# A change to a kernel

A Trainium2 kernel in Tile for eight cores. Each change is traced through the code before it is run; then its result is given, and at the end why.

## The inputs

From the reference program:

~~~python
D_MODEL = 1024
BATCH = 1
SEQ = 1024
DEPTH = 1
N_MIXERS = 4
GROUP_WIDTH = D_MODEL // N_MIXERS
N_HEADS = 4
HEAD_DIM = GROUP_WIDTH // N_HEADS
CHUNK = 64
CONV_WIDTH = 4
GLA_RANK = 16
GLA_TAU = 16.0
ROPE_BASE = 10000.0
N_GROUPS = 4
EXPERTS_PER_GROUP = 4
N_EXPERTS = N_GROUPS * EXPERTS_PER_GROUP
TOP_K = 2
D_EXPERT = D_MODEL // 2
ALPHA = (2 * DEPTH) ** 0.25
BETA = (8 * DEPTH) ** -0.25
LN_EPS = 1e-5
NORM_EPS = 1e-6
W = GROUP_WIDTH
IN_SPLITS = (W, W, W, W, W, W, W, W, N_HEADS, N_HEADS, W, W, W, W, GLA_RANK, W, W, W, W)
IN_DIM = 16 * W + 2 * N_HEADS + GLA_RANK
kernel_name = "hybrid_parallel_mixer_moe_block"
_first_inputs = setup_float32
_narrow_inputs = setup_float32
~~~

The reference program's inputs, by name, type and shape, before any split over the cores:

~~~text
x: bfloat16 [1, 1024, 1024]
c: bfloat16 [1, 1024]
ada_w: bfloat16 [1, 1024, 6144]
ada_b: bfloat16 [1, 6144]
w_in: bfloat16 [1, 1024, 4120]
mlstm_conv: bfloat16 [1, 4, 512]
mlstm_gate_b: bfloat16 [1, 8]
gla_w2: bfloat16 [1, 16, 256]
gla_b2: bfloat16 [1, 256]
hgrn_lb: bfloat16 [1, 256]
ret_norm: bfloat16 [1, 256]
mlstm_norm: bfloat16 [1, 256]
gla_norm: bfloat16 [1, 256]
hgrn_norm: bfloat16 [1, 256]
w_out: bfloat16 [1, 1024, 1024]
ln1_g: bfloat16 [1, 1024]
ln1_b: bfloat16 [1, 1024]
router_w: bfloat16 [1024, 16]
router_b: bfloat16 [16]
exp_w1: bfloat16 [1, 16, 1024, 512]
exp_w3: bfloat16 [1, 16, 1024, 512]
exp_w2: bfloat16 [1, 16, 512, 1024]
ln2_g: bfloat16 [1, 1024]
ln2_b: bfloat16 [1, 1024]
~~~

## The kernel

This version passes the check below. Parts that the changes do not touch are left out, as marked.

~~~python
import numpy as np
import ml_dtypes
import concourse.bass as bass
from concourse import mybir
from concourse.kernels.custom_comms.mesh import tile_mesh_allgather_device, tile_mesh_alltoall_device, tile_mesh_einops_device
BF = mybir.dt.bfloat16
F32 = mybir.dt.float32
U16 = mybir.dt.uint16
OP = mybir.AluOpType
AF = mybir.ActivationFunctionType
AX = mybir.AxisListType
G8 = [list(range(8))]
ALPHA = 2.0 ** 0.25
ALL = ("core_a", "core_b", "hbm")
HEAD = ("core_a", "core_b")
def input_shard_spec():
    return {
        "ada_w": (None, None, ALL),
        "ada_b": (None, ALL),
        "gla_w2": (None, None, HEAD),
        "gla_b2": (None, HEAD),
        "ret_norm": (None, HEAD),
# ... lines 23 to 29 left out
BAT = [(0, 4), (4, 6), (6, 8), (8, 10), (10, 11)]
def _tables():
# ... lines 32 to 37 left out
    t["maskb"] = np.tile(m, (1, 4))
# ... lines 39 to 68 left out
    c4 = np.tile(c, (4, 1))
    s4 = np.tile(s, (4, 1))
# ... lines 71 to 87 left out
    t["i11"] = np.tile(np.arange(11), (128, 1)).astype(np.float32)
    t["islot"] = np.tile(np.arange(1408), (128, 1)).astype(np.int16)
    t["bavg"] = np.stack([(p[:, None] // w == p[None, :] // w) / w for w in (2, 4, 8)], 1).astype(np.float32)
    om = np.zeros((128, 5, 11), np.float32)
    of = np.zeros((128, 5), np.float32)
    for b, (b0, b1) in enumerate(BAT):
        w = 8 // (b1 - b0)
        om[p, b, b0 + p % 8 // w] = w
        of[:, b] = p % w
    t["own"] = np.concatenate([om.reshape(128, 55), of], 1)
    sel = np.zeros((8, 15, 128), np.float32)
    for c in range(8):
        sel[c, 7 + c] = 1
    i_ = 0
    for nb in (4, 2, 1):
        for c in range(nb):
            sel[(p % (8 // nb)) * nb + c, i_, p] = 1
            i_ += 1
    t["sel"] = sel.astype(bf)
    t["per"] = per
    pk = {}
    pk["ident"] = t.pop("ident")
    pk["rk"] = np.concatenate([np.concatenate([t["cs"][r % 2].reshape(128, 1024), t["dret"][r // 2], np.pad(t["qret"][r], ((0, 64), (0, 0)))], 1)[None] for r in range(8)])
    pk["cb"] = np.concatenate([t["perm"], t["blk"], t["cenm"], t["tri"], t["alid"].reshape(128, 256), t["maskb"].view(bf)], 1)
    pk["fr"] = np.concatenate([t["per"], t["wret"][np.arange(8) // 2]], 2)
    pk["fc"] = np.concatenate([t["cm"], t["bavg"].reshape(128, 384).astype(np.float32), t["i11"], t["own"]], 1)
    pk["sel"] = t["sel"]
    pk["islot"] = t["islot"]
    t = pk
    return t
def kernel(tc, ins, outs):
# ... lines 119 to 123 left out
    V, S, P, T = nc.vector, nc.scalar, nc.gpsimd, nc.tensor
    tb = {k: nc.inline_tensor(v, name="tb_" + k) for k, v in _tables().items()}
    def act(o, i, f, bias=None, scale=None):
        kw = {}
        if bias is not None:
            kw["bias"] = bias
        if scale is not None:
            kw["scale"] = scale
        return S.activation(o, i, f, **kw)
    def mm(o, l, r, start, stop, sk=False):
        return T.matmul(o, l, r, start=start, stop=stop, skip_group_check=sk)
    def after(a, b):
        tc.add_manual_dep(a.ins, b.ins.name, mybir.DependencyInfo(mybir.DependencyClass.NoSync, mybir.DependencyReason.DATA), reason="engine order")
    def tables(name, *prev):
        t = S.preload_act_table_set(name)
        for p_ in prev:
            after(t, p_)
        return t
    from contextlib import ExitStack
    top = ExitStack()
    with top:
        cst = top.enter_context(tc.sbuf_pool(name="cst", bufs=1))
        ps = top.enter_context(tc.psum_pool(name="ps", bufs=1))
        def pst(name, shape=(128, 512), dt=F32, tag="ps", bufs=4):
            return ps.tile(list(shape), dt, name=name, tag=tag, bufs=bufs)
        def load(name, shape, dt, src, eng=None, pool=None):
            x = (pool or cst).tile(list(shape), dt, name=name)
            (eng or nc.sync).dma_start(out=x[:], in_=src)
            return x
        ident = cst.tile([128, 128], BF, name="ident")
        modc = cst.tile([128, 48], F32, name="modc")
        WO = cst.tile([128, 8, 1024], BF, name="WO", tag="WO", bufs=1)
        W13 = cst.tile([128, 8, 16, 2, 64], BF, name="W13")
        RW = cst.tile([128, 8, 16], BF, name="RW")
        rbt = cst.tile([128, 16], BF, name="rbt")
        xres = cst.tile([128, 1024], BF, name="xres")
        yT = [cst.tile([128, 8, 64], BF, name="yT%d" % a) for a in range(2)]
        yR = [cst.tile([128, 8, 64], BF, name="yR%d" % a) for a in range(2)]
        with tc.sbuf_pool(name="mx", bufs=1) as mx:
            c8 = load("c8", (8, 128), BF, ins["c"][0].rearrange("(k p) -> k p", k=8), pool=mx)
            nc.sync.dma_start(out=ident[:], in_=tb["ident"][:, :])
            ada = mx.tile([128, 8, 768], BF, name="ada", tag="ada")
# ... lines 166 to 168 left out
            xs = mx.tile([128, 4, 1024], BF, name="xs", tag="xs")
            xv = ins["x"][0, bass.ds(half * 512, 512), :].rearrange("(n p) d -> p n d", p=128)
            nc.sync.dma_start(out=xs[:], in_=xv)
            xh = mx.tile([4, 1024], BF, name="xh")
# ... lines 173 to 175 left out
            cwt = mx.tile([128, 4], BF, name="cwt")
            wl = mx.tile([128, 8, 96], BF, name="wl")
# ... lines 178 to 182 left out
            gbt = mx.tile([96, 1], BF, name="gbt")
            nc.gpsimd.dma_start(out=gbt[32:33, :], in_=ins["mlstm_gate_b"][0:1, bass.ds(head, 1)])
            nc.gpsimd.dma_start(out=gbt[64:65, :], in_=ins["mlstm_gate_b"][0:1, bass.ds(head + 4, 1)])
            colb = mx.tile([128, 4], BF, name="colb")
# ... lines 187 to 190 left out
            OFF = [0, 256, 1024, 1280, 512, 1536, 768, 1792, 2056, 3096, 2312, 3352, 2568, 3608, 2824, 3864]
            wi = cst.tile([128, 8, 16, 64], BF, name="wi", tag="wiw2", bufs=1)
            nc.sync.dma_start(out=wl[:, :, 0:16], in_=win[:, :, 3080:3096])
            lnr = cst.tile([8, 4, 128], BF, name="lnr")
            sel = load("sel", (8, 15, 128), BF, tb["sel"][:, :, :])
            rk = mx.tile([128, 2048], BF, name="rk")
            cb = cst.tile([128, 1280], BF, name="cb")
            fc = cst.tile([128, 967], F32, name="fc")
# ... lines 199 to 209 left out
            cm, bavg, i11 = fc[:, 0:512], fc[:, 512:896].rearrange("p (a f) -> p a f", a=3), fc[:, 896:907]
# ... lines 211 to 225 left out
            islot = cst.tile([128, 1408], mybir.dt.int16, name="islot")
            nc.sync.dma_start(out=islot[:], in_=tb["islot"][:, :])
            nc.sync.dma_start(out=rbt[:], in_=ins["router_b"][:].partition_broadcast(128))
            z8 = mx.tile([128, 32], F32, name="z8")
            V.memset(z8[:], 1.0)
            V.memset(z8[:].rearrange("p (c t) -> p c t", t=8)[:, :, 0:1], 0.0)
            rmask = mx.tile([128, 512], BF, name="rmask")
            V.memset(rmask[:], 1.0)
            V.memset(rmask[:].rearrange("p (c t) -> p c t", t=16)[:, :, 0:1], 0.0)
            one1 = cst.tile([1, 128], BF, name="one1")
            V.memset(one1[:], 1.0)
            nones = cst.tile([1, 128], F32, name="nones")
            V.memset(nones[:], -1.0)
            onef = cst.tile([1, 1], F32, name="onef")
            V.memset(onef[:], 1.0)
            zrow = cst.tile([1, 512], BF, name="zrow")
            V.memset(zrow[:], 0.0)
            epsn = cst.tile([128, 1], F32, name="epsn")
            V.memset(epsn[:], 1e-6)
            epsl = cst.tile([128, 1], F32, name="epsl")
            V.memset(epsl[:], 1e-5)
            ones64 = mx.tile([128, 64], BF, name="ones64")
            V.memset(ones64[:], 1.0)
            th = mx.tile([8, 128], F32, name="th")
            ld6 = tables("natural_log_exp_and_others", act(th[:], c8[:], AF.Tanh, scale=0.5))
            cd = mx.tile([8, 128], F32, name="cd")
            V.scalar_tensor_tensor(cd[:], th[:], 1.0, c8[:], OP.add, OP.mult)
            cdb = mx.tile([8, 128], BF, name="cdb")
# ... lines 254 to 256 left out
            condT = mx.tile([128, 8], BF, name="condT")
# ... lines 258 to 263 left out
            mod6 = mx.tile([128, 6], F32, name="mod6")
            V.tensor_copy(mod6[:], pm[:])
            tile_mesh_allgather_device(tc, modc[:].rearrange("p (r j) -> p r j", r=8), mod6[:], "R p f -> S p R f", replica_groups=G8)
            sc1p = mx.tile([128, 8], F32, name="sc1p")
            V.tensor_scalar(sc1p[:], modc[:, 8:16], 1.0, None, OP.add)
            xT = mx.tile([128, 8, 512], BF, name="xT")
# ... lines 270 to 286 left out
            hh = mx.tile([128, 8, 3], F32, name="hh")
            V.tensor_tensor(hh[:], pth[:, :, 0:3], sc1p[:].unsqueeze(2).to_broadcast([128, 8, 3]), OP.mult)
            V.tensor_tensor(hh[:], hh[:], modc[:, 0:8].unsqueeze(2).to_broadcast([128, 8, 3]), OP.add)
            hhb = mx.tile([128, 8, 3], BF, name="hhb")
            V.tensor_scalar(hhb[:], hh[:], per[:, 0:1], None, OP.mult)
            onesq = cst.tile([128, 128], F32, name="onesq")
            V.memset(onesq[:], 1.0)
            onesb = cst.tile([128, 128], BF, name="onesb")
            V.memset(onesb[:], 1.0)
            cols = mx.tile([128, 4], F32, name="cols")
# ... lines 297 to 299 left out
            gb = mx.tile([96, 1], F32, name="gb")
            V.tensor_copy(gb[32:33, :], gbt[32:33, :])
            V.tensor_copy(gb[64:65, :], gbt[64:65, :])
            cwf = mx.tile([128, 4], F32, name="cwf")
            V.tensor_copy(cwf[:], cwt[:])
            dgs = mx.tile([128, 4, 128], BF, name="dgs")
            for k in range(4):
                V.tensor_scalar(dgs[:, k, :], ident[:], cwf[:, k:k + 1], None, OP.mult)
            def proj(name, s0, **kw):
                p_ = pst(name, **kw)
                for k in range(8):
                    mm(p_[:], wi[:, k, s0:s0 + 2, :], hT[:, k, :], k == 0, k == 7)
                return p_
# ... lines 313 to 315 left out
            lrb = mx.tile([16, 512], BF, name="lrb")
            V.tensor_copy(lrb[:], plr[0:16, :])
            irow = mx.tile([1, 512], F32, name="irow")
            act(irow[:], plr[32:33, :], AF.Identity, bias=gb[32:33, :])
            frow = mx.tile([1, 512], F32, name="frow")
            act(frow[:], plr[64:65, :], AF.Identity, bias=gb[64:65, :])
            fa = mx.tile([1, 512], F32, name="fa")
# ... lines 323 to 333 left out
            M0 = mx.tile([1, 512], F32, name="M0", tag="M0")
            V.tensor_tensor_scan(M0[:], arow[:], arow[:], -1e30, OP.max, OP.max)
            mex = mx.tile([128, 8], F32, name="mex")
            V.memset(mex[:], 0.0)
            V.scalar_tensor_tensor(mex[0:1, 0:1], M0[:, 511:512], 0.0, Brow[:, 511:512], OP.max, OP.add)
            mrc = mx.tile([128, 8, 8], F32, name="mrc")
            tile_mesh_allgather_device(tc, mrc[:], mex[:], "R p f -> S p R f", replica_groups=G8)
            minr = mx.tile([1, 1], F32, name="minr")
# ... lines 342 to 346 left out
            lnf = cst.tile([8, 6, 128], BF, name="lnf")
            V.tensor_copy(lnf[:, 0:4, :], lnr[:])
            identf = cst.tile([128, 128], F32, name="identf")
# ... lines 350 to 354 left out
            g1r = cst.tile([128, 1024], BF, name="g1r")
            for hf in range(2):
                pb = pst("pb", tag="pf", bufs=1)
                for q in range(4):
                    mm(pb[:, 128 * q:128 * q + 128], sel[:, 7 + 4 * hf + q, :], lnf[:, 5, :], True, True, True)
                act(g1r[:, 512 * hf:512 * hf + 512], pb[:], AF.Copy)
            g2r = cst.tile([128, 1024], BF, name="g2r")
            for hf in range(2):
                pb = pst("pb", tag="pf", bufs=1)
                for q in range(4):
                    mm(pb[:, 128 * q:128 * q + 128], sel[:, 7 + 4 * hf + q, :], lnf[:, 4, :], True, True, True)
                act(g2r[:, 512 * hf:512 * hf + 512], pb[:], AF.Copy)
            pz = pst("pz", (64, 512))
            mm(pz[:], gw2[:], lrb[:], True, True)
            Z = mx.tile([128, 512], F32, name="Z", tag="tA")
# ... lines 370 to 372 left out
            kB = mx.tile([128, 512], F32, name="kB")
            V.tensor_copy(kB[0:64, :], pKB[0:64, :])
            za = mx.tile([128, 512], F32, name="za", tag="tB")
# ... lines 376 to 382 left out
            lf = mx.tile([128, 512], F32, name="lf", tag="tC")
            V.scalar_tensor_tensor(lf[:], Z[:], 0.0, zl[:], OP.min, OP.subtract)
            ka = mx.tile([128, 512], F32, name="ka", tag="tmp", bufs=2)
# ... lines 386 to 388 left out
            Gc = mx.tile([128, 512], F32, name="Gc")
            V.tensor_tensor_scan(Gc[:], rmask[:], lf[:], 0.0, OP.mult, OP.add)
            G3 = Gc[:].rearrange("p (c t) -> p c t", t=16)
            E2 = mx.tile([128, 512], F32, name="E2", tag="tB")
            V.tensor_tensor(E2[:].rearrange("p (c t) -> p c t", t=16), G3[:, :, 15:16].to_broadcast([128, 32, 16]), G3, OP.subtract)
            E1 = mx.tile([128, 512], F32, name="E1", tag="tA")
            V.tensor_tensor(E1[:].rearrange("p (c t) -> p c t", t=16), G3, G3[:, :, 7:8].to_broadcast([128, 32, 16]), OP.subtract)
            ge = mx.tile([128, 32], F32, name="ge")
            V.tensor_copy(ge[:], G3[:, :, 15:16].rearrange("p c t -> p (c t)"))
            ac = mx.tile([128, 32], F32, name="ac")
            act(ac[:], ge[:], AF.Exp)
            az = mx.tile([128, 32], F32, name="az")
            V.tensor_tensor(az[:], ac[:], z8[:], OP.mult)
            gcum = mx.tile([128, 32], F32, name="gcum")
            V.tensor_tensor_scan(gcum[:], rmask[:, 1:2].to_broadcast([128, 32]), ge[:], 0.0, OP.mult, OP.add)
            V.tensor_tensor(gcum[:], gcum[:], ge[:], OP.subtract)
            dcs = mx.tile([128, 32], F32, name="dcs")
            act(dcs[:], gcum[:], AF.Exp)
            ex = {}
            for nm, src, sc, bi in (("kt", E2, None, None), ("qp", E1, None, per[:, 1:2]), ("kp", E1, -1.0, None), ("qt", Gc, None, per[:, 1:2])):
                e_ = mx.tile([128, 512], F32, name="exqp", tag="tC") if nm == "qp" else src
                act(e_[:], src[:], AF.Exp, bias=bi, scale=sc)
                ex[nm] = e_
            Kt = mx.tile([128, 512], BF, name="Kt")
            V.tensor_tensor(Kt[:], kB[:], ex["kt"][:], OP.mult)
            pQB = proj("pQB", 8)
            qB = mx.tile([128, 512], F32, name="qB")
            act(qB[0:64, :], pQB[0:64, :], AF.Copy)
            tq = mx.tile([128, 512], F32, name="tq", tag="tmp", bufs=2)
# ... lines 418 to 421 left out
            Qp = mx.tile([128, 512], BF, name="Qp")
            V.tensor_tensor(Qp[:], qB[:], ex["qp"][:], OP.mult)
            Kp = mx.tile([128, 512], BF, name="Kp")
            V.tensor_tensor(Kp[:], kB[:], ex["kp"][:], OP.mult)
            Qt = mx.tile([128, 512], BF, name="Qt")
            P.tensor_tensor(Qt[:], qB[:], ex["qt"][:], OP.mult)
            Qi = mx.tile([128, 512], BF, name="Qi")
# ... lines 429 to 432 left out
            rb_ = mx.tile([128, 512], BF, name="rb_", tag="Pm", bufs=2)
# ... lines 434 to 436 left out
            r1 = mx.tile([128, 512], BF, name="r1", tag="Pr", bufs=2)
            V.tensor_tensor(r1[:], rb_[:], cs[:, 0, :], OP.mult)
            r2 = mx.tile([128, 512], BF, name="r2", tag="Pr", bufs=2)
            V.tensor_tensor(r2[:], prr[:], cs[:, 1, :], OP.mult)
            QA = mx.tile([128, 512], BF, name="QA")
            KA = mx.tile([128, 512], BF, name="KA")
# ... lines 443 to 448 left out
            xe = mx.tile([128, 515], BF, name="xe")
            V.tensor_copy(xe[:, 0:3], pMh[:])
            act(xe[:, 3:515], pM[:], AF.Copy)
            Vt = mx.tile([128, 4, 4, 64], BF, name="Vt")
# ... lines 453 to 461 left out
            tcv = mx.tile([128, 512], F32, name="tcv", tag="tmp", bufs=2)
# ... lines 463 to 468 left out
            tga = mx.tile([128, 512], F32, name="tga", tag="tmp", bufs=2)
# ... lines 470 to 472 left out
            gA = mx.tile([128, 512], BF, name="gA")
# ... lines 474 to 476 left out
            tgb = mx.tile([128, 512], F32, name="tgb", tag="tmp", bufs=2)
# ... lines 478 to 480 left out
            gB = mx.tile([128, 512], BF, name="gB")
            after(V.scalar_tensor_tensor(gB[0:64, :], tgb[0:64, :], 1.0, pGB[0:64, :], OP.add, OP.mult), minr_)
            V.tensor_scalar(gB[64:128, :], tgb[64:128, :], 0.5, 0.5, OP.mult, OP.add)
            W2 = cst.tile([128, 8, 1024], BF, name="W2", tag="wiw2", bufs=1)
            nc.sync.dma_start(out=W2[:], in_=ins["exp_w2"][0].rearrange("(a b) f d -> (b f) a d", b=2))
            gAc = mx.tile([128, 512], BF, name="gAc")
            V.tensor_scalar(gAc[0:64, :], gA[0:64, :], cols[0:64, 1:2], None, OP.mult)
            V.tensor_scalar(gAc[64:128, :], rmask[64:128, :], 0.0, cols[64:128, 1:2], OP.mult, OP.add)
            gBc = mx.tile([128, 512], BF, name="gBc")
# ... lines 490 to 495 left out
            for q in range(2):
# ... lines 497 to 500 left out
                PB = mx.tile([128, 512], BF, name="PB%d" % q, tag="PB%d" % q, bufs=1)
# ... lines 502 to 506 left out
            VB = mx.tile([128, 4, 2, 64, 8], BF, name="VB", tag="ada")
            Sb = mx.tile([128, 33, 64], BF, name="Sb", tag="xs")
            vbm = mx.tile([128, 8], BF, name="vbm")
            V.tensor_copy(vbm[:], maskb[:, 15:128:16])
            vbm2 = mx.tile([128, 8], BF, name="vbm2")
            V.tensor_copy(vbm2[:], vbm[:])
            for J in range(4):
# ... lines 514 to 516 left out
                Kw = mx.tile([128, 128], BF, name="KwB", bufs=2)
# ... lines 518 to 524 left out
                azb = mx.tile([128, 64, 8], F32, name="azb", tag="azb", bufs=1)
                act(azb[:], az[:, 8 * J:8 * J + 8].unsqueeze(1).to_broadcast([128, 64, 8]), AF.Copy)
                St = mx.tile([128, 64, 8], F32, name="St", bufs=2)
# ... lines 528 to 540 left out
            sx = mx.tile([128, 2, 72], BF, name="sx")
# ... lines 542 to 545 left out
            Mb = mx.tile([128, 512], F32, name="Mb")
# ... lines 547 to 550 left out
            acol = mx.tile([128, 4], F32, name="acol")
            V.tensor_copy(acol[:], pac[:])
            wj = mx.tile([128, 4], F32, name="wj")
            act(wj[:], acol[:], AF.Exp, bias=Mb[:, 511:512])
            pS = pst("pS", (128, 72))
            for J in range(4):
                pk = pst("pk", (128, 128), BF)
                T.transpose(pk[:], KA[:, 128 * J:128 * J + 128], ident[:])
                Kw = mx.tile([128, 128], BF, name="Kw", bufs=2)
# ... lines 560 to 566 left out
            srx = mx.tile([128, 8, 144], BF, name="srx")
# ... lines 568 to 570 left out
            for J in range(4):
# ... lines 572 to 575 left out
                Pr = mx.tile([128, 512], BF, name="Pr", tag="Pr", bufs=2)
# ... lines 577 to 580 left out
                ag = mx.tile([128, 512], F32, name="ag", bufs=2)
# ... lines 582 to 584 left out
                Pm = mx.tile([128, 512], BF, name="Pm", tag="Pm", bufs=2)
# ... lines 586 to 590 left out
            minb = mx.tile([128, 1], F32, name="minb")
            V.scalar_tensor_tensor(minb[:], pmi[:], -1.0, per[:, 3:4], OP.mult, OP.add)
            Wq = mx.tile([128, 512], F32, name="Wq", tag="tA")
            act(Wq[64:128, :], Mb[64:128, :], AF.Exp, bias=minb[64:128, :])
            qAi = mx.tile([128, 512], BF, name="qAi")
# ... lines 596 to 600 left out
            Fl = mx.tile([128, 512], F32, name="Fl", tag="tB")
            act(Fl[64:128, :], pmb[64:128, :], AF.Exp)
            V.tensor_scalar(Fl[64:128, :], Fl[64:128, :], 2.0 ** -63, None, OP.max)
            sin = mx.tile([128, 2, 72], BF, name="sin")
            sin_ = V.tensor_scalar(sin[:].rearrange("p a f -> p (a f)"), srx[:, bass.ds(head * 2, 1), :].rearrange("p a f -> p (a f)"), per[:, 0:1], None, OP.mult)
            nrep = mx.tile([128, 64], BF, name="nrep")
# ... lines 607 to 615 left out
            oBs = mx.tile([128, 512], BF, name="oBs", tag="Pm", bufs=2)
            act(oBs[0:64, :], oB[0:64, :], AF.Copy)
            V.tensor_tensor(oBs[64:128, :], oB[64:128, :], gB[64:128, :], OP.mult)
            dd = mx.tile([128, 512], F32, name="dd", tag="tmp", bufs=2)
            act(dd[64:128, :], dn[64:128, :], AF.Abs)
            sqb = mx.tile([128, 512], BF, name="sqb", tag="Pm", bufs=2)
# ... lines 622 to 627 left out
            rsb = mx.tile([128, 512], F32, name="rsb", tag="tmp", bufs=2)
            after(act(rsb[:], pvb[:], AF.Ln, bias=epsn[:]), ld6)
            act(rsb[:], rsb[:], AF.Exp, scale=-0.5)
            oAs = mx.tile([128, 512], BF, name="oAs", tag="Pr", bufs=2)
            V.tensor_copy(oAs[0:64, :], oA[0:64, :])
            og = mx.tile([128, 512], F32, name="og", tag="tA")
# ... lines 634 to 637 left out
            sq = mx.tile([128, 512], BF, name="sq", tag="Pr", bufs=2)
            act(sq[:], pmn[:], AF.Square)
            tB = mx.tile([128, 512], BF, name="tB", tag="PB1", bufs=1)
# ... lines 641 to 645 left out
            rs = mx.tile([128, 512], F32, name="rs", tag="tmp", bufs=2)
            after(act(rs[:], pvr[:], AF.Ln, bias=epsn[:]), ld6)
            act(rs[:], rs[:], AF.Exp, scale=-0.5)
            tA = mx.tile([128, 512], F32, name="tA", tag="tB")
# ... lines 650 to 655 left out
        with tc.sbuf_pool(name="tk", bufs=1, reuse_waits="tile") as tk:
# ... lines 657 to 664 left out
            ln1r = tk.tile([128, 2, 1024], BF, name="ln1r")
# ... lines 666 to 670 left out
            hA = cst.tile([128, 8], F32, name="hA")
            hC = cst.tile([128, 8], F32, name="hC")
            s2p = cst.tile([128, 8], F32, name="s2p")
# ... lines 674 to 678 left out
            hCb = cst.tile([128, 8], BF, name="hCb")
            V.tensor_copy(hCb[:], hC[:])
            RWf = cst.tile([128, 8, 16], F32, name="RWf")
            V.tensor_copy(RWf[:], RW[:])
            RWs = cst.tile([128, 8, 16], BF, name="RWs")
# ... lines 684 to 687 left out
            rbias = cst.tile([1, 16], F32, name="rbias")
            V.tensor_copy(rbias[:], prb[:])
            st = tk.tile([128, 2, 6], F32, name="st")
            for hf in range(2):
                V.bn_stats(st[:, hf, :], rr[hf][:])
            mv = tk.tile([128, 2], F32, name="mv")
            V.bn_aggr(mv[:], st[:].rearrange("p a b -> p (a b)"))
            rs_ = tk.tile([128, 1], F32, name="rs_")
            after(act(rs_[:], mv[:, 1:2], AF.Ln, bias=epsl[:]), ld6)
            act(rs_[:], rs_[:], AF.Exp, scale=-0.5)
            nmr = tk.tile([128, 1], F32, name="nmr")
            V.scalar_tensor_tensor(nmr[:], mv[:, 0:1], -1.0, rs_[:], OP.mult, OP.mult)
            xn = tk.tile([128, 1024], BF, name="xn")
            V.tensor_scalar(xn[:, 0:512], rr[0][:], mv[:, 0:1], rs_[:], OP.subtract, OP.mult)
            act(xn[:, 512:1024], rr[1][:], AF.Identity, bias=nmr[:], scale=rs_[:])
            hx = tk.tile([128, 8, 128], BF, name="hx")
# ... lines 704 to 712 left out
            x1 = tk.tile([128, 1024], BF, name="x1")
            xg = nc.dram_tensor("xg", [1024, 1024], BF, kind="Internal")
# ... lines 715 to 717 left out
            x1g = nc.dram_tensor("x1g", [1024, 1024], BF, kind="Internal")
# ... lines 719 to 722 left out
            mxl = tk.tile([128, 1], F32, name="mxl")
            V.tensor_reduce(mxl[:], plg[:], AX.X, OP.max, negate=True)
            pe = tk.tile([128, 16], F32, name="pe")
            sm = tk.tile([128, 1], F32, name="sm")
            sil_ = tables("silu_and_others", S.activation(pe[:], plg[:], AF.Exp, bias=mxl[:], accum_out=sm[:]))
            V.reciprocal(sm[:], sm[:])
            pb_ = tk.tile([128, 4, 4], F32, name="pb_")
            pbf = pb_[:].rearrange("p a b -> p (a b)")
            V.tensor_scalar(pbf, pe[:], sm[:], None, OP.mult)
            sl_ = tk.tile([128, 4, 4], F32, name="sl_")
            V.tensor_tensor(sl_[:].rearrange("p a b -> p (a b)"), pbf, rbt[:], OP.add)
            hi = tk.tile([128, 4, 2], F32, name="hi")
            lo = tk.tile([128, 4, 2], F32, name="lo")
            V.tensor_tensor(hi[:], sl_[:, :, 0:2], sl_[:, :, 2:4], OP.max)
            V.tensor_tensor(lo[:], sl_[:, :, 0:2], sl_[:, :, 2:4], OP.min)
            t1 = tk.tile([128, 4], F32, name="t1")
            u1 = tk.tile([128, 4], F32, name="u1")
            u2 = tk.tile([128, 4], F32, name="u2")
# ... lines 741 to 744 left out
            gs = tk.tile([128, 4], F32, name="gs")
            V.tensor_tensor(gs[:], t1[:], u1[:], OP.add)
            gm = tk.tile([128, 1], F32, name="gm")
            V.tensor_reduce(gm[:], gs[:], AX.X, OP.max)
            eq = tk.tile([128, 5], F32, name="eq")
# ... lines 750 to 752 left out
            ing = tk.tile([128, 4], F32, name="ing")
            V.tensor_tensor(ing[:], eq[:, 1:5], eq[:, 0:4], OP.subtract)
            wm = tk.tile([128, 4, 4], F32, name="wm")
# ... lines 756 to 758 left out
            ws = tk.tile([128, 1], F32, name="ws")
            V.tensor_reduce(ws[:], wm[:], AX.XY, OP.add)
            V.reciprocal(ws[:], ws[:])
            gt = tk.tile([128, 24], BF, name="gt")
# ... lines 763 to 765 left out
            gall = tk.tile([128, 8, 24], BF, name="gall")
            tile_mesh_allgather_device(tc, gall[:], gt[:], "R p f -> S p R f", replica_groups=G8, stream="ag")
            NT = 11
# ... lines 769 to 774 left out
            nti = tk.tile([128, 4], I32, name="nti")
            V.tensor_scalar(nti[:], pp[:, 8, :], 63.5, 1.0 / 128, OP.add, OP.mult)
            ntf = tk.tile([128, 4], F32, name="ntf")
            V.tensor_copy(ntf[:], nti[:])
            ends = tk.tile([128, 4], F32, name="ends")
            V.tensor_tensor_scan(ends[:], onesq[:, 0:4], ntf[:], 0.0, OP.mult, OP.add)
            base = tk.tile([128, 4], F32, name="base")
            V.tensor_tensor(base[:], ends[:], ntf[:], OP.subtract)
            V.tensor_scalar(base[:], base[:], 128.0, None, OP.mult)
            pos3 = tk.tile([128, 8, 4], F32, name="pos3")
            V.tensor_tensor(pos3[:], pp[:, 0:8, :], base[:].unsqueeze(1).to_broadcast([128, 8, 4]), OP.add)
            V.tensor_tensor(pos3[:], pos3[:], fl, OP.mult)
            pos = tk.tile([128, 8], F32, name="pos")
            V.tensor_reduce(pos[:], pos3[:], AX.X, OP.add)
            gi = tk.tile([128, NT], F32, name="gi")
# ... lines 790 to 792 left out
            gii = tk.tile([128, NT], I32, name="gii")
            V.tensor_copy(gii[:], gi[:])
            oi = tk.tile([128, 2, NT], I32, name="oi")
            ip = tk.tile([128, NT, 2], BF, name="ip")
            g4 = tk.tile([128, NT, 4], F32, name="g4")
            hg = tk.tile([128, NT, 1024], BF, name="hg")
            for j0, j1 in ((0, 2), (2, 6), (6, 11)):
                n = j1 - j0
                OH = tk.tile([128, 8, 640], BF, name="OH", bufs=2)
# ... lines 802 to 807 left out
                gs_ = tk.tile([128, 5, 24], F32, name="gs_", bufs=2)
# ... lines 809 to 811 left out
                ot = tk.tile([128, 5, 2], F32, name="ot", bufs=2)
# ... lines 813 to 821 left out
            own_ = tk.tile([128, 128], BF, name="own_")
            S.copy(own_[:].rearrange("p (q x) -> p q x", x=8), ident[:, bass.ds(pid * 16, 16)].unsqueeze(2).to_broadcast([128, 16, 8]))
            mm(po_[:], own_[:], ip[:], True, True)
            ow = tk.tile([128, NT], F32, name="ow")
            V.tensor_reduce(ow[:], po_[:], AX.X, OP.add)
            ow5 = tk.tile([128, 5, NT], F32, name="ow5")
            V.tensor_tensor(ow5[:], fc[:, 907:962].rearrange("p (b j) -> p b j", b=5), ow[:].unsqueeze(1).to_broadcast([128, 5, NT]), OP.mult)
            owr = tk.tile([128, 5], F32, name="owr")
            V.tensor_reduce(owr[:], ow5[:], AX.X, OP.add)
            oix = tk.tile([128, 5], I32, name="oix")
            V.tensor_tensor(oix[:], owr[:], fc[:, 962:967], OP.add)
            xrs = {}
            for b, (b0, b1) in enumerate(BAT):
                nb = b1 - b0
                xrs[b] = tk.tile([128, nb, 128], BF, name="xr2", tag="xr%d" % b)
                P.indirect_dma_start(out=xrs[b][:].rearrange("p c n -> p (c n)"), out_offset=None, in_=x1g[:, :].rearrange("t (f c) -> (t f) c", c=nb * 128),
                                     in_offset=bass.IndirectOffsetOnAxis(ap=oix[:, b:b + 1].bitcast(mybir.dt.uint32), axis=0))
            LT = {}
            si_ = 0
            for nb in (4, 2, 1):
                LT[nb] = cst.tile([128, 2, nb, 128], BF, name="LT%d" % nb)
# ... lines 843 to 850 left out
            def tr(j):
# ... lines 852 to 854 left out
                if j == b0:
                    ysbs[b] = tk.tile([128, nb, 1024], BF, name="ysb", tag="ysb%d" % nb, bufs=1 if nb == 4 else 2)
                hs = tk.tile([128, 8, 128], BF, name="hs", bufs=3)
# ... lines 858 to 866 left out
            def up(j):
# ... lines 868 to 875 left out
                si = tk.tile([128, 4, 64], F32, name="si", bufs=2)
                act(si[:], ph[:, :, 0, :], AF.Silu)
                V.tensor_tensor(si[:], si[:], g4[:, j, :].unsqueeze(2).to_broadcast([128, 4, 64]), OP.mult)
                aa = tk.tile([128, 4, 64], BF, name="aa", bufs=2)
                V.tensor_tensor(aa[:], si[:], ph[:, :, 1, :], OP.mult)
                st_[j] = (b, gv, aa)
            def down1(j):
                b, gv, aa = st_[j]
                pa = pst("pa", (128, 2, 128), BF, tag="pf", bufs=1)
                for q in range(2):
                    T.transpose(pa[:, q, :], aa[:, 2 * q:2 * q + 2, :].rearrange("p a b -> p (a b)"), ident[:])
                aT = tk.tile([128, 2, 128], BF, name="aT", bufs=2)
                act(aT[:], pa[:], AF.Copy)
                st_[j] = b, gv, aT
            def down2(j):
                b, gv, aT = st_[j]
                b0, b1 = BAT[b]
                nb = b1 - b0
                ysb = ysbs[b]
                py = [pst("py0", tag="oA", bufs=1), pst("py1", tag="oB", bufs=1)]
                for hf in range(2):
                    for q in range(2):
                        mm(py[hf][:], aT[:, q, :], W2[:, bass.ds(gv * 2 + q, 1), 512 * hf:512 * hf + 512], q == 0, q == 1)
                V.tensor_tensor(ysb[:, j - b0, 0:512], py[0][:], g2r[:, 0:512], OP.mult)
                act(ysb[:, j - b0, 512:1024], py[1][:], AF.Copy)
            OA = cst.tile([128, 8, 1024], BF, name="OA", tag="WO", bufs=1)
            za = tk.tile([128, 8, 640], BF, name="za", tag="OH", bufs=2)
            for b, (b0, b1) in enumerate(BAT):
                nb = b1 - b0
                oals[b] = OA[:, 0:4, :] if b == 0 else OA[:, 2 * b + 2:2 * b + 4, :] if b < 3 else tk.tile([128, nb, 1024], BF, name="oal", tag="oal%d" % b, bufs=1)[:]
                if b >= 2:
                    zs[b] = za[:, :, 256 * b - 512:256 * b - 512 + 128 * nb]
            flat = lambda a: a.rearrange("p a b -> p (a b)")
            by8 = lambda a: flat(a).rearrange("p (f m) -> p f m", f=8)
            tail = ExitStack()
            cc = []
            def open_(b):
                cc.append(tail.enter_context(tc.collective(replica_groups=G8, sems=8, stream="tail", shared_outs=[by8(o_) for o_ in oals.values()] + [za[:]])))
            def send(sem, o_, i_, **kw):
                inc = cc[0].remote_dma_broadcast_einops(o_, i_, remote_sem=cc[0].sems[sem], **kw)
                P.push(cc[0].last_trigger)
                cc[0].wait_inc(cc[0].sems[sem], inc, acquire=[o_])
            def reduce_(b):
                nb = BAT[b][1] - BAT[b][0]
                if b < 2:
                    zs[b] = tk.tile([128, nb, 128], BF, name="z", tag="z%d" % nb, bufs=1)
                    tile_mesh_einops_device(tc, flat(zs[b][:]), by8(ysbs[b][:]), reduce="R (S p) f m -> S (p f) m", op=OP.add, sizes={"S": 8, "p": 16, "f": 8}, replica_groups=G8, stream=b)
                else:
                    send(b + 3, zs[b], by8(ysbs[b][:]), rearrange="R (S p) f m -> S (p f) R m", sizes={"S": 8, "p": 16, "f": 8})
            def norm2(b):
# ... lines 926 to 928 left out
                r2 = tk.tile([128, nb, 128], F32, name="r2", tag="r2%d" % nb, bufs=1 if nb == 4 else 2)
                if b >= 2:
                    pz = pst("pzr", (128, nb * 128), tag="acc", bufs=1)
                    for r in range(8):
                        mm(pz[:], ident[:], z[:, r, :], r == 0, r == 7)
                    zr = pz[:]
                    yield
                if b < 2:
                    P.tensor_scalar(fl_(r2[:]), fl_(xr2[:]), ALPHA, None, OP.mult)
                    yield
                    P.tensor_tensor(fl_(r2[:]), fl_(r2[:]), fl_(zs[b][:]), OP.add)
# ... lines 940 to 942 left out
                s6 = tk.tile([128, 6], F32, name="s6", bufs=2)
                V.bn_stats(s6[:], fl_(r2[:]))
                if b >= 2:
                    yield
                mq = tk.tile([128, 2], F32, name="mq", bufs=2)
                V.bn_aggr(mq[:], s6[:])
                if b >= 2:
                    yield
                V.scalar_tensor_tensor(mq[:, 1:2], mq[:, 0:1], mq[:, 0:1], mq[:, 1:2], OP.mult, OP.add)
                yield
                pst2 = pst("pst2", (128, 2), tag="acc", bufs=1)
                mm(pst2[:], bavg[:, (4, 2, 1).index(nb), :], mq[:], True, True)
                if b >= 2:
                    yield
                mn = tk.tile([128, 2], F32, name="mn", bufs=2)
                V.tensor_copy(mn[:], pst2[:])
                if b >= 2:
                    yield
                vr = tk.tile([128, 1], F32, name="vr", bufs=2)
                V.scalar_tensor_tensor(vr[:], mn[:, 0:1], mn[:, 0:1], mn[:, 1:2], OP.mult, OP.subtract)
                if b >= 2:
                    yield
                V.tensor_scalar(vr[:], vr[:], -1.0, 0.0, OP.mult, OP.max)
                if b >= 2:
                    yield
                if b < 2:
                    y = tk.tile([128, 1], F32, name="rq_y", bufs=2)
                    t = tk.tile([128, 1], F32, name="rq_t", bufs=2)
# ... lines 971 to 983 left out
                ob = obs[b] = tk.tile([128, nb, 128], BF, name="ob", tag="ob%d" % nb, bufs=1 if nb == 4 else 2)
# ... lines 985 to 988 left out
            def gather_(b):
                send(b, by8(oals[b]), flat(obs[b][:]), repeat="R (q f) m -> S (R q) f m", sizes={"q": 16, "f": 8})
            def scatter_(b):
                b0, b1 = BAT[b]
                anchor = P.last()
                for j in range(b0, b1):
                    sc = nc.gpsimd.indirect_dma_start(out=out[0], out_offset=bass.IndirectOffsetOnAxis(ap=oi[:, 1, j:j + 1].bitcast(mybir.dt.uint32), axis=0),
                                                 in_=oals[b][:, j - b0], in_offset=None, bounds_check=1023, oob_is_err=False)
                    for p_ in scs:
                        tc.declare_no_dep(sc.ins, p_.ins, reason="each token is in one slot: the rows differ")
                    scs.append(sc)
                    after(sc, anchor)
                P.push(sc)
# ... lines 1002 to 1004 left out
                    def push(self, r):
                        if last and last[0] is not r:
                            after(r, last.pop())
                        last[:] = [r]
                    def last(self):
                        return last[0]
                    def __getattr__(self, n):
                        f = getattr(eng, n)
                        def call(*a, **k):
                            r = f(*a, **k)
                            if hasattr(r, "ins"):
                                self.push(r)
                            return r
                        return call if callable(f) else f
                return Ordered()
            V, S, T, P = ordered(V), ordered(S), ordered(T), ordered(P)
            gens = {}
            def step(b):
                if b not in gens:
                    gens[b] = norm2(b)
                return next(gens[b], gens) is not gens
            def norm(b):
                while step(b):
                    pass
            def both(b):
                while step(b) | step(b + 1):
                    pass
            hooks = {(1, 4): [(step, 0), (step, 1)], (3, 4): [(reduce_, 0)], (5, 4): [(reduce_, 1), (step, 0), (open_, 0)], (6, 2): [(step, 0)], (6, 4): [(step, 1)],
                     (7, "m"): [(step, 0)], (7, 2): [(step, 1), (step, 0)], (7, 4): [(reduce_, 2)],
                     (8, "m"): [(norm, 0), (gather_, 0)], (8, 2): [(step, 1)], (9, "m"): [(norm, 1), (gather_, 1), (scatter_, 0)], (9, 2): [(step, 2)],
                     (9, 4): [(reduce_, 3), (step, 2), (step, 2), (step, 2)],
                     (10, 1): [(step, 2)],
                     (10, 4): [(reduce_, 4), (norm, 2), (gather_, 2), (scatter_, 1)] + [(step, 3)] * 4 + [(both, 3), (scatter_, 2), (gather_, 3), (gather_, 4), (scatter_, 3), (scatter_, 4)]}
            def run(j, w):
                for f_, b in hooks.get((j, w), ()):
                    f_(b)
# ... lines 1041 to 1057 left out
~~~

## The check

Each version is built for the chip and then run in the instruction-level simulator with its race detector on. The run must end, and the outputs must be finite and agree with the reference within bounds. A version can fail by a data race, a semaphore race, a deadlock, NaN or inf, wrong values, a read of memory that it has not written, or a refusal by the build. The simulator fills memory that was never written with NaN and refuses most reads of bytes that still belong to an earlier tile. Tile gives a tile its slot at its first write; tiles of one tag take their slots in the order in which the code first writes them, while other ready work may be reordered; a deadlock over slots is found when the kernel is built.

## Change 1, to the kernel above

~~~diff
--- before.py
+++ after.py
@@ -27,7 +27,7 @@
         "exp_w3": (None, None, None, ALL),
         "exp_w2": (None, None, ALL, None),
     }
-BAT = [(0, 4), (4, 6), (6, 8), (8, 10), (10, 11)]
+BAT = [(0, 2), (2, 4), (4, 6), (6, 8), (8, 10), (10, 11)]
 def _tables():
     bf = ml_dtypes.bfloat16
     t = {}
@@ -87,19 +87,19 @@
     t["tri"] = (p[:, None] < p[None, :]).astype(np.float32).astype(bf)
     t["i11"] = np.tile(np.arange(11), (128, 1)).astype(np.float32)
     t["islot"] = np.tile(np.arange(1408), (128, 1)).astype(np.int16)
-    t["bavg"] = np.stack([(p[:, None] // w == p[None, :] // w) / w for w in (2, 4, 8)], 1).astype(np.float32)
-    om = np.zeros((128, 5, 11), np.float32)
-    of = np.zeros((128, 5), np.float32)
+    t["bavg"] = np.stack([(p[:, None] // w == p[None, :] // w) / w for w in (4, 8)], 1).astype(np.float32)
+    om = np.zeros((128, 6, 11), np.float32)
+    of = np.zeros((128, 6), np.float32)
     for b, (b0, b1) in enumerate(BAT):
         w = 8 // (b1 - b0)
         om[p, b, b0 + p % 8 // w] = w
         of[:, b] = p % w
-    t["own"] = np.concatenate([om.reshape(128, 55), of], 1)
-    sel = np.zeros((8, 15, 128), np.float32)
+    t["own"] = np.concatenate([om.reshape(128, 66), of], 1)
+    sel = np.zeros((8, 11, 128), np.float32)
     for c in range(8):
-        sel[c, 7 + c] = 1
+        sel[c, 3 + c] = 1
     i_ = 0
-    for nb in (4, 2, 1):
+    for nb in (2, 1):
         for c in range(nb):
             sel[(p % (8 // nb)) * nb + c, i_, p] = 1
             i_ += 1
@@ -110,7 +110,7 @@
     pk["rk"] = np.concatenate([np.concatenate([t["cs"][r % 2].reshape(128, 1024), t["dret"][r // 2], np.pad(t["qret"][r], ((0, 64), (0, 0)))], 1)[None] for r in range(8)])
     pk["cb"] = np.concatenate([t["perm"], t["blk"], t["cenm"], t["tri"], t["alid"].reshape(128, 256), t["maskb"].view(bf)], 1)
     pk["fr"] = np.concatenate([t["per"], t["wret"][np.arange(8) // 2]], 2)
-    pk["fc"] = np.concatenate([t["cm"], t["bavg"].reshape(128, 384).astype(np.float32), t["i11"], t["own"]], 1)
+    pk["fc"] = np.concatenate([t["cm"], t["bavg"].reshape(128, 256).astype(np.float32), t["i11"], t["own"]], 1)
     pk["sel"] = t["sel"]
     pk["islot"] = t["islot"]
     t = pk
@@ -192,10 +192,10 @@
             wi = cst.tile([128, 8, 16, 64], BF, name="wi", tag="wiw2", bufs=1)
             nc.sync.dma_start(out=wl[:, :, 0:16], in_=win[:, :, 3080:3096])
             lnr = cst.tile([8, 4, 128], BF, name="lnr")
-            sel = load("sel", (8, 15, 128), BF, tb["sel"][:, :, :])
+            sel = load("sel", (8, 11, 128), BF, tb["sel"][:, :, :])
             rk = mx.tile([128, 2048], BF, name="rk")
             cb = cst.tile([128, 1280], BF, name="cb")
-            fc = cst.tile([128, 967], F32, name="fc")
+            fc = cst.tile([128, 851], F32, name="fc")
             for sl in (10, 11, 8, 9, 0, 1, 2, 3, 4, 5, 12, 13, 6, 7, 14, 15):
                 nc.sync.dma_start(out=wi[:, :, sl, :], in_=win[:, :, bass.ds(head * 64 + OFF[sl], 64)])
                 if sl == 9:
@@ -207,7 +207,7 @@
             perm, blk, cenm, tri = (cb[:, 128 * i_:128 * i_ + 128] for i_ in range(4))
             alid = cb[:, 512:768].rearrange("p (a f) -> p a f", a=2)
             maskb = cb[:, 768:1280].bitcast(U16)
-            cm, bavg, i11 = fc[:, 0:512], fc[:, 512:896].rearrange("p (a f) -> p a f", a=3), fc[:, 896:907]
+            cm, bavg, i11 = fc[:, 0:512], fc[:, 512:768].rearrange("p (a f) -> p a f", a=2), fc[:, 768:779]
             for a, n in enumerate(("ln1_g", "ln1_b", "ln2_g", "ln2_b")):
                 nc.sync.dma_start(out=lnr[:, a, :], in_=ins[n][0].rearrange("(k c) -> k c", k=8))
             nc.sync.dma_start(out=colb[0:64, 1:2], in_=ins["ret_norm"][:, :].rearrange("o p -> p o"))
@@ -356,13 +356,13 @@
             for hf in range(2):
                 pb = pst("pb", tag="pf", bufs=1)
                 for q in range(4):
-                    mm(pb[:, 128 * q:128 * q + 128], sel[:, 7 + 4 * hf + q, :], lnf[:, 5, :], True, True, True)
+                    mm(pb[:, 128 * q:128 * q + 128], sel[:, 3 + 4 * hf + q, :], lnf[:, 5, :], True, True, True)
                 act(g1r[:, 512 * hf:512 * hf + 512], pb[:], AF.Copy)
             g2r = cst.tile([128, 1024], BF, name="g2r")
             for hf in range(2):
                 pb = pst("pb", tag="pf", bufs=1)
                 for q in range(4):
-                    mm(pb[:, 128 * q:128 * q + 128], sel[:, 7 + 4 * hf + q, :], lnf[:, 4, :], True, True, True)
+                    mm(pb[:, 128 * q:128 * q + 128], sel[:, 3 + 4 * hf + q, :], lnf[:, 4, :], True, True, True)
                 act(g2r[:, 512 * hf:512 * hf + 512], pb[:], AF.Copy)
             pz = pst("pz", (64, 512))
             mm(pz[:], gw2[:], lrb[:], True, True)
@@ -824,12 +824,12 @@
             mm(po_[:], own_[:], ip[:], True, True)
             ow = tk.tile([128, NT], F32, name="ow")
             V.tensor_reduce(ow[:], po_[:], AX.X, OP.add)
-            ow5 = tk.tile([128, 5, NT], F32, name="ow5")
-            V.tensor_tensor(ow5[:], fc[:, 907:962].rearrange("p (b j) -> p b j", b=5), ow[:].unsqueeze(1).to_broadcast([128, 5, NT]), OP.mult)
-            owr = tk.tile([128, 5], F32, name="owr")
+            ow5 = tk.tile([128, 6, NT], F32, name="ow5")
+            V.tensor_tensor(ow5[:], fc[:, 779:845].rearrange("p (b j) -> p b j", b=6), ow[:].unsqueeze(1).to_broadcast([128, 6, NT]), OP.mult)
+            owr = tk.tile([128, 6], F32, name="owr")
             V.tensor_reduce(owr[:], ow5[:], AX.X, OP.add)
-            oix = tk.tile([128, 5], I32, name="oix")
-            V.tensor_tensor(oix[:], owr[:], fc[:, 962:967], OP.add)
+            oix = tk.tile([128, 6], I32, name="oix")
+            V.tensor_tensor(oix[:], owr[:], fc[:, 845:851], OP.add)
             xrs = {}
             for b, (b0, b1) in enumerate(BAT):
                 nb = b1 - b0
@@ -838,7 +838,7 @@
                                      in_offset=bass.IndirectOffsetOnAxis(ap=oix[:, b:b + 1].bitcast(mybir.dt.uint32), axis=0))
             LT = {}
             si_ = 0
-            for nb in (4, 2, 1):
+            for nb in (2, 1):
                 LT[nb] = cst.tile([128, 2, nb, 128], BF, name="LT%d" % nb)
                 for c in range(nb):
                     pln = pst("pln", (128, 2, 128), tag="pf", bufs=1)
@@ -853,7 +853,7 @@
                 b0, b1 = BAT[b]
                 nb = b1 - b0
                 if j == b0:
-                    ysbs[b] = tk.tile([128, nb, 1024], BF, name="ysb", tag="ysb%d" % nb, bufs=1 if nb == 4 else 2)
+                    ysbs[b] = tk.tile([128, nb, 1024], BF, name="ysb", tag="ysb%d" % nb, bufs=2)
                 hs = tk.tile([128, 8, 128], BF, name="hs", bufs=3)
                 pT = [pst("pT%d" % q, (128, 4, 128), BF) for q in range(2)]
                 for k in range(8):
@@ -902,22 +902,22 @@
             za = tk.tile([128, 8, 640], BF, name="za", tag="OH", bufs=2)
             for b, (b0, b1) in enumerate(BAT):
                 nb = b1 - b0
-                oals[b] = OA[:, 0:4, :] if b == 0 else OA[:, 2 * b + 2:2 * b + 4, :] if b < 3 else tk.tile([128, nb, 1024], BF, name="oal", tag="oal%d" % b, bufs=1)[:]
-                if b >= 2:
-                    zs[b] = za[:, :, 256 * b - 512:256 * b - 512 + 128 * nb]
+                oals[b] = OA[:, 2 * b:2 * b + 2, :] if b < 4 else tk.tile([128, nb, 1024], BF, name="oal", tag="oal%d" % b, bufs=1)[:]
+                if b >= 3:
+                    zs[b] = za[:, :, 256 * b - 768:256 * b - 768 + 128 * nb]
             flat = lambda a: a.rearrange("p a b -> p (a b)")
             by8 = lambda a: flat(a).rearrange("p (f m) -> p f m", f=8)
             tail = ExitStack()
             cc = []
             def open_(b):
-                cc.append(tail.enter_context(tc.collective(replica_groups=G8, sems=8, stream="tail", shared_outs=[by8(o_) for o_ in oals.values()] + [za[:]])))
+                cc.append(tail.enter_context(tc.collective(replica_groups=G8, sems=9, stream="tail", shared_outs=[by8(o_) for b_, o_ in oals.items() if b_] + [za[:]])))
             def send(sem, o_, i_, **kw):
                 inc = cc[0].remote_dma_broadcast_einops(o_, i_, remote_sem=cc[0].sems[sem], **kw)
                 P.push(cc[0].last_trigger)
                 cc[0].wait_inc(cc[0].sems[sem], inc, acquire=[o_])
             def reduce_(b):
                 nb = BAT[b][1] - BAT[b][0]
-                if b < 2:
+                if b < 3:
                     zs[b] = tk.tile([128, nb, 128], BF, name="z", tag="z%d" % nb, bufs=1)
                     tile_mesh_einops_device(tc, flat(zs[b][:]), by8(ysbs[b][:]), reduce="R (S p) f m -> S (p f) m", op=OP.add, sizes={"S": 8, "p": 16, "f": 8}, replica_groups=G8, stream=b)
                 else:
@@ -926,14 +926,14 @@
                 nb = BAT[b][1] - BAT[b][0]
                 z, xr2, lt = zs.get(b), xrs[b], LT[nb]
                 fl_ = lambda a: a.rearrange("p a b -> p (a b)")
-                r2 = tk.tile([128, nb, 128], F32, name="r2", tag="r2%d" % nb, bufs=1 if nb == 4 else 2)
-                if b >= 2:
+                r2 = tk.tile([128, nb, 128], F32, name="r2", tag="r2%d" % nb, bufs=2)
+                if b >= 3:
                     pz = pst("pzr", (128, nb * 128), tag="acc", bufs=1)
                     for r in range(8):
                         mm(pz[:], ident[:], z[:, r, :], r == 0, r == 7)
                     zr = pz[:]
                     yield
-                if b < 2:
+                if b < 3:
                     P.tensor_scalar(fl_(r2[:]), fl_(xr2[:]), ALPHA, None, OP.mult)
                     yield
                     P.tensor_tensor(fl_(r2[:]), fl_(r2[:]), fl_(zs[b][:]), OP.add)
@@ -942,30 +942,30 @@
                     V.scalar_tensor_tensor(fl_(r2[:]), fl_(xr2[:]), ALPHA, zr, OP.mult, OP.add)
                 s6 = tk.tile([128, 6], F32, name="s6", bufs=2)
                 V.bn_stats(s6[:], fl_(r2[:]))
-                if b >= 2:
+                if b >= 3:
                     yield
                 mq = tk.tile([128, 2], F32, name="mq", bufs=2)
                 V.bn_aggr(mq[:], s6[:])
-                if b >= 2:
+                if b >= 3:
                     yield
                 V.scalar_tensor_tensor(mq[:, 1:2], mq[:, 0:1], mq[:, 0:1], mq[:, 1:2], OP.mult, OP.add)
                 yield
                 pst2 = pst("pst2", (128, 2), tag="acc", bufs=1)
-                mm(pst2[:], bavg[:, (4, 2, 1).index(nb), :], mq[:], True, True)
-                if b >= 2:
+                mm(pst2[:], bavg[:, (2, 1).index(nb), :], mq[:], True, True)
+                if b >= 3:
                     yield
                 mn = tk.tile([128, 2], F32, name="mn", bufs=2)
                 V.tensor_copy(mn[:], pst2[:])
-                if b >= 2:
+                if b >= 3:
                     yield
                 vr = tk.tile([128, 1], F32, name="vr", bufs=2)
                 V.scalar_tensor_tensor(vr[:], mn[:, 0:1], mn[:, 0:1], mn[:, 1:2], OP.mult, OP.subtract)
-                if b >= 2:
+                if b >= 3:
                     yield
                 V.tensor_scalar(vr[:], vr[:], -1.0, 0.0, OP.mult, OP.max)
-                if b >= 2:
+                if b >= 3:
                     yield
-                if b < 2:
+                if b < 3:
                     y = tk.tile([128, 1], F32, name="rq_y", bufs=2)
                     t = tk.tile([128, 1], F32, name="rq_t", bufs=2)
                     i32 = mybir.dt.int32
@@ -981,13 +981,17 @@
                 else:
                     act(vr[:], vr[:], AF.Ln, bias=epsl[:])
                     act(vr[:], vr[:], AF.Exp, scale=-0.5)
-                ob = obs[b] = tk.tile([128, nb, 128], BF, name="ob", tag="ob%d" % nb, bufs=1 if nb == 4 else 2)
+                ob = obs[b] = tk.tile([128, nb, 128], BF, name="ob", tag="ob%d" % nb, bufs=2)
                 yield
                 V.scalar_tensor_tensor(fl_(r2[:]), fl_(r2[:]), mn[:, 0:1], fl_(lt[:, 0]), OP.subtract, OP.mult)
                 yield
                 V.scalar_tensor_tensor(fl_(ob[:]), fl_(r2[:]), vr[:], fl_(lt[:, 1]), OP.mult, OP.add)
             def gather_(b):
-                send(b, by8(oals[b]), flat(obs[b][:]), repeat="R (q f) m -> S (R q) f m", sizes={"q": 16, "f": 8})
+                kw = dict(repeat="R (q f) m -> S (R q) f m", sizes={"q": 16, "f": 8})
+                if b:
+                    send(b, by8(oals[b]), flat(obs[b][:]), **kw)
+                else:
+                    tile_mesh_einops_device(tc, by8(oals[b]), flat(obs[b][:]), replica_groups=G8, stream="tail", **kw)
             def scatter_(b):
                 b0, b1 = BAT[b]
                 anchor = P.last()
@@ -1029,12 +1033,13 @@
             def both(b):
                 while step(b) | step(b + 1):
                     pass
-            hooks = {(1, 4): [(step, 0), (step, 1)], (3, 4): [(reduce_, 0)], (5, 4): [(reduce_, 1), (step, 0), (open_, 0)], (6, 2): [(step, 0)], (6, 4): [(step, 1)],
-                     (7, "m"): [(step, 0)], (7, 2): [(step, 1), (step, 0)], (7, 4): [(reduce_, 2)],
-                     (8, "m"): [(norm, 0), (gather_, 0)], (8, 2): [(step, 1)], (9, "m"): [(norm, 1), (gather_, 1), (scatter_, 0)], (9, 2): [(step, 2)],
-                     (9, 4): [(reduce_, 3), (step, 2), (step, 2), (step, 2)],
-                     (10, 1): [(step, 2)],
-                     (10, 4): [(reduce_, 4), (norm, 2), (gather_, 2), (scatter_, 1)] + [(step, 3)] * 4 + [(both, 3), (scatter_, 2), (gather_, 3), (gather_, 4), (scatter_, 3), (scatter_, 4)]}
+            hooks = {(0, 4): [(step, 0), (step, 1)], (1, 4): [(reduce_, 0)], (2, 4): [(step, 0)], (3, 2): [(step, 0)], (3, 4): [(reduce_, 1)],
+                     (4, "m"): [(step, 0)], (4, 2): [(step, 0)], (4, 4): [(step, 1)], (5, "m"): [(norm, 0), (gather_, 0)], (5, 2): [(step, 1)], (5, 4): [(reduce_, 2), (step, 2), (open_, 0)],
+                     (6, "m"): [(step, 1)], (6, 2): [(step, 1), (scatter_, 0)], (6, 4): [(step, 2)], (7, "m"): [(norm, 1), (gather_, 1)], (7, 2): [(step, 2)], (7, 4): [(reduce_, 3)],
+                     (8, "m"): [(step, 2)], (8, 2): [(step, 2), (scatter_, 1)], (9, "m"): [(norm, 2), (gather_, 2)], (9, 2): [(step, 3)],
+                     (9, 4): [(reduce_, 4), (step, 3), (step, 3), (step, 3)],
+                     (10, 1): [(step, 3)],
+                     (10, 4): [(reduce_, 5), (norm, 3), (gather_, 3), (scatter_, 2)] + [(step, 4)] * 4 + [(both, 4), (scatter_, 3), (gather_, 4), (gather_, 5), (scatter_, 4), (scatter_, 5)]}
             def run(j, w):
                 for f_, b in hooks.get((j, w), ()):
                     f_(b)
~~~

### Trace

1. Hunks in order.
- `BAT`: six batches, five of width 2 and one of width 1.
- `_tables`: `bavg` has two widths, `om`/`of` six batches, `sel` 11 planes, `fc` packs 256 columns of `bavg`.
- Loads: `sel` (8, 11, 128), `fc` 851 columns, and new views of `fc`.
- `g1r`/`g2r`: sel planes `3 + 4 * hf + q`.
- `ow5`, `owr`, `oix`: six batches. `LT`: widths 2 and 1.
- Tags `ysb2`, `r22`, `ob2`: two slots for five batches. `z2`: one slot, now three tiles.
- `oals`, `za`: batches 0..3 in `OA`, and 3..5 in `za`.
- `open_`: 9 semaphores, `oals[0]` not in `shared_outs`. `reduce_`: threshold 3.
- `norm2`: threshold 3. `gather_(0)`: its own collective on stream "tail". `hooks`: new schedule.

2. Table columns. `fc` is 512 + 256 + 11 + 66 + 6 = 851. The views are 512:768, 768:779, 779:845 and 845:851, so they tile it exactly. `sel` has 2 + 1 = 3 planes for `LT`, then 8 at 3..10; the largest index used is 3 + 4 + 3 = 10. The DMA that fills `fc` and any other reader of `sel` stand in left-out lines, which are not judged here.

3. Does the narrower `bavg` pair with the right width? `(2, 1).index(nb)` gives 0 for nb=2, whose matrix has w=4, and 1 for nb=1 with w=8. For nb=2, `by8(ysbs[b][:])` splits 2048 columns into f=8 pieces of 256, and a token owns four of them, in partitions p//4. The mean over four adjacent partitions is right. `om` uses `p % 8 // 4` for the tile and `of` uses `p % 4` for the chunk, and x1g rows `(t f)` have f = 1024/256 = 4, so `w * token + p % 4` is the row. The residual is matched.

4. Batch storage. `OA[:, 2 * b:2 * b + 2, :]` for b = 0..3 covers 0:2, 2:4, 4:6 and 6:8. `za` offsets `256 * b - 768` are 0, 256 and 512, ending at 256, 512 and 640. All disjoint and inside. `oal4` is 2 x 1024 and `oal5` 1 x 1024, the sizes that old batches 3 and 4 had. Tags `ysb4`, `z4`, `r24`, `ob4` and the width-4 `LT` vanish, so space shrinks there.

5. Semaphores of the open collective. Gathers 1..5 use sems 1..5; reduces 3, 4, 5 use `b + 3` = 6, 7, 8. With `sems=9` the last index is 8, and no index serves two sends. Sem 0 has no increment and no wait, because `gather_(0)` takes the other branch. No wait can be met by a different batch's increment.

6. Can `zs[1]` land on `zs[0]` before it is read? `z2` has one slot. Batch 0: `(0, 4)` runs the first step (`P.tensor_scalar`), `(1, 4)` makes `zs[0]` through `reduce_`, and `(2, 4)` issues `P.tensor_tensor(fl_(r2[:]), fl_(r2[:]), fl_(zs[b][:]), OP.add)`, its only reader. `reduce_(1)` comes at `(3, 4)`, later in the code than that read. Batch 1 adds at `(4, 4)`; `reduce_(2)` is at `(5, 4)`. Batch 2 adds at `(6, 4)`. Each reader is issued before the next tile's first write, so the slot wait for `zs[b+1]` points backwards only. For `OA`, which inherits the slot of `WO`, the writer is remote, so a peer must learn of the release; the collective's ready handshake must do this. That code is the builder's and is not shown.

7. Is `zs[b]` defined when the generator needs it? `z = zs.get(b)` at the first step yields None for b = 0..2, but those branches read `zs[b]` at the second step, after `reduce_`. For b >= 3, `z` comes from `za`, set in the setup loop before any hook. If left-out code never calls `run(0, 4)`, the steps slip by one and `norm` still exhausts the generator; every `zs` exists before its read either way.

8. `ysb2`, two slots. `ysbs[2]` is first written in `down2(4)`; its slot belonged to `ysbs[0]`, read by `reduce_(0)` at `(1, 4)`. `ysbs[3]` at `down2(6)` follows `reduce_(1)` at `(3, 4)`; `ysbs[4]` at `down2(8)` follows `reduce_(2)` at `(5, 4)`. The `tile()` call in `tr` may come earlier, but the slot is taken at the first write, so there is no cycle. Every reduce hook sits at its batch's last tile: 1, 3, 5, 7, 9, 10.

9. `r22` and `ob2`. Batches 0 and 1 take the two `r2` slots at `(0, 4)`. Batch 2 writes at `(5, 4)`, after `(norm, 0)` at `(5, "m")`. Batch 3's first `r2` write is its second step at `(9, 4)`, after `(norm, 1)` at `(7, "m")`; batch 4's comes in `(10, 4)` after `(norm, 2)` at `(9, "m")`. For `ob`: batch 2 reuses batch 0's slot after `gather_(0)`, 3 reuses 1's after `gather_(1)` at `(7, "m")`, and 4 reuses 2's after `gather_(2)`. All frees precede.

10. PSUM `acc`, one buffer. For b < 3 the matmul into `pst2` and the copy into `mn` have no yield between them, so an interleaved generator cannot enter. Batch 3's `pz` at `(9, 2)` follows `(norm, 2)`. In `both(4)`, batch 4 has done four steps; its fifth issues the `pst2` matmul, then batch 5 issues its `pz`. PE waits on the Vector copy in batch 4's sixth step, and that copy needs only the finished `pst2`. No loop arises.

11. `gather_(0)` on stream "tail". It is issued at `(5, "m")` with `out=by8(oals[0])`, [128, 8, 256], from `flat(obs[0])`, [128, 256]: 16 x 8 partitions in, 8 x 16 partitions by 8 pieces out, consistent with the einops string. `obs[0]` is complete because `(norm, 0)` stands before it in the same list. `open_` at `(5, 4)` then reuses the stream name, and its `shared_outs` skips batch 0, so the two write disjoint parts of `OA`. Could the second use race with the first's semaphores? The default stream already carries consecutive allgathers for `modc` and `mrc`, so consecutive use of one stream is an established form; whether mixing it with explicit sems differs is not printed. `repeat=` as a keyword of `tile_mesh_einops_device` is a new use as well.

12. Nothing else may need another stream while "tail" is open: after `open_` come only `reduce_(3..5)` and `gather_(1..5)`, all through `send`. `reduce_(2)` stands before `open_` in the same hook list, and its `stream=2` is distinct.

13. `scatter_(0)` at `(6, 2)`. `P.last()` is non-empty: `(step, 2)` at `(5, 4)` pushed a `P.tensor_scalar`. The scatters read `OA[:, 0:2]`, written by `gather_(0)`, so a tracked dependency holds them. The Trainium skill's DMA page says that only the completion semaphore's full count shows landed data, and queue order does not; here the wait comes from that dependency. Could a blocked Pool queue starve a peer? Every core's `gather_(0)` needs only work issued before it, so the wait ends. Later sends such as `gather_(1)` queue behind it on every core alike.

14. Activation and arithmetic. Batches 0..2 take the `rq_y` path, so Ln first runs in `(norm, 3)` at `(10, 4)`, after the last Silu, where old batch 2 had it. The `pz` of 256 fp32 columns (1 KiB) stays inside one 2 KiB bank, as the skill's PSUM page sizes it.

15. Weighing. No printed line yields a certain fault. The riskiest new access is the write of `zs[1]` into the single `z2` slot, closed by the add at `(2, 4)` before `reduce_(1)` at `(3, 4)`. Next is stream "tail" used twice, closed by the disjoint `shared_outs` as far as shown. What remains is unseen builder behaviour, a semaphore fault there ranking first. The forecast is a pass.

Verdict before the run: it passes the check (chance of passing: 73 in 100).

### Result

The version passed the check.

## Why change 1 passed

A near version deadlocked:

~~~text
concourse.bass_interp.DeadlockException: Deadlock detected!
Tile r2_1558 (needed by I-1559, InstTensorScalarPtr from kernel.py::1018) is waiting for a slot of tag 'r22' of pool 'tk' (bufs=2); all of that tag's slots are held by r2_1554, r2_1556.
If the tiles on a line above must be live at the same time, raise bufs= for their tag or give some of them another tag.
Core 0, ins I-1679, InstTensorTensor from kernel.py::1018 deadlocked waiting for instruction I-1559, InstTensorScalarPtr from kernel.py::1018 to start in instruction I-1679
[cut]
~~~

From that version to this one:

~~~diff
--- before.py
+++ after.py
@@ -1034,6 +1034,6 @@
                 while step(b) | step(b + 1):
                     pass
-            hooks = {(0, 4): [(step, 0), (step, 1), (step, 2)], (1, 4): [(reduce_, 0)], (2, 4): [(step, 0)], (3, 2): [(step, 0)], (3, 4): [(reduce_, 1)],
-                     (4, "m"): [(step, 0)], (4, 2): [(step, 0)], (4, 4): [(step, 1)], (5, "m"): [(norm, 0), (gather_, 0)], (5, 2): [(step, 1)], (5, 4): [(reduce_, 2), (open_, 0)],
+            hooks = {(0, 4): [(step, 0), (step, 1)], (1, 4): [(reduce_, 0)], (2, 4): [(step, 0)], (3, 2): [(step, 0)], (3, 4): [(reduce_, 1)],
+                     (4, "m"): [(step, 0)], (4, 2): [(step, 0)], (4, 4): [(step, 1)], (5, "m"): [(norm, 0), (gather_, 0)], (5, 2): [(step, 1)], (5, 4): [(reduce_, 2), (step, 2), (open_, 0)],
                      (6, "m"): [(step, 1)], (6, 2): [(step, 1), (scatter_, 0)], (6, 4): [(step, 2)], (7, "m"): [(norm, 1), (gather_, 1)], (7, 2): [(step, 2)], (7, 4): [(reduce_, 3)],
                      (8, "m"): [(step, 2)], (8, 2): [(step, 2), (scatter_, 1)], (9, "m"): [(norm, 2), (gather_, 2)], (9, 2): [(step, 3)],
~~~

The place where this could most easily have broken is the two-slot tag `r22`, now shared by five batches (`bufs=2`). Tile gives a slot at the first write, which for batches 0 to 2 is `P.tensor_scalar(fl_(r2[:]), fl_(xr2[:]), ALPHA, None, OP.mult)` in the first step. Batches 0 and 1 take both slots at `(0, 4)`. A slot is freed only after the last reader of that batch's `r2`, the final `V.scalar_tensor_tensor` into `ob`.

The passing version starts batch 2 with `(step, 2)` at `(5, 4)`, after `(norm, 0)` at `(5, "m")` has issued that reader.

The near version had `(step, 2)` at `(0, 4)`. Its message names a third `r2`, needed by an `InstTensorScalarPtr`, waiting while `r2_1554` and `r2_1556` hold all slots of `r22`. `P` is wrapped by `ordered`, whose `after(r, last.pop())` chains Pool work, so batch 0's later `P.tensor_tensor` stands behind the blocked instruction; the message's waiting `InstTensorTensor` I-1679 is likely that add. The add must run before batch 0 can finish and free its slot, so the cycle closes.

Later batches also come after a release: batch 3's `r2` write at `(9, 4)` follows `(norm, 1)`, and batch 4's follows `(norm, 2)`.

On a chip. No chip run of this version is shown, and a pass in the simulator leaves that open.

The trace in hindsight. Step 9 decided it: it assigns the two `r2` slots and puts batch 2's write after `(norm, 0)`. It did not mention the Pool chain that makes an early write fatal.

Step 7 is false for batch 2: `(reduce_, 2)` stands before `(step, 2)` in the list at `(5, 4)`, so `zs.get(b)` already returns the tile at that batch's first step, and only batches 0 and 1 get None. It does no harm, because the add reads `zs[b]`.

The pass settles for the simulator step 11's doubts over stream "tail" and `repeat=`. Step 6's handshake was a guess about the builder.

To carry over. When batches are split so that more of them share a tag's slots, check for each batch that its first write is issued after the last reader of the slot's earlier tile, especially on an engine whose instructions are chained in code order.
